# A change to a kernel

A Trainium2 kernel in Tile. Each change is traced through the code before it is run; then its result is given, and at the end why.

## The inputs

From the reference program:

~~~python
D_MODEL = 1024
BATCH = 1
SEQ = 512
DEPTH = 1
DEC_BATCH = 8
DEC_SEQ = 16
PAST_LEN = 1024
CHUNK = 64
A_GROUPS = 4
A_GDIM = 64
A_WIDTH = A_GROUPS * A_GDIM
SGU_LEN = 128
B_HEADS = 4
B_DK = 64
B_DV = 2 * B_DK
B_WIDTH = B_HEADS * B_DV
B_QK = B_HEADS * 2 * B_DK
QBLK = 128
C_HEADS = 4
C_DK = 64
C_DV = 64
C_WIDTH = C_HEADS * C_DV
CONV_W = 4
C_QKV = C_HEADS * (2 * C_DK + C_DV)
D_MIX = A_WIDTH + B_WIDTH + C_WIDTH
P_A = 2 * A_WIDTH
P_B = 2 * B_QK + B_WIDTH
P_C = C_QKV + C_WIDTH + 2 * C_HEADS
P_IN = P_A + P_B + P_C
PEER_HEADS = 8
PEER_NKEYS = 128
PEER_N = PEER_NKEYS * PEER_NKEYS
PEER_DQ = 256
PEER_TOPK = 16
PEER_BLOCK = 512
DN_ALPHA = (2 * DEPTH) ** 0.25
DN_BETA = (8 * DEPTH) ** -0.25
LN_EPS = 1e-5
kernel_name = "hybrid_stream_encoder_step"
_first_inputs = setup_inputs
_narrow_inputs = setup_inputs
~~~

The reference program's inputs, by name, type and shape:

~~~text
x_prompt: float32 [1, 512, 1024]
x_sample: float32 [8, 16, 1024]
cache_k: float32 [1, 8, 1024, 4, 128]
cache_v: float32 [1, 8, 1024, 4, 128]
state_gdn: float32 [1, 8, 4, 64, 64]
state_conv: float32 [1, 8, 3, 768]
c_prompt: float32 [1, 1024]
c_sample: float32 [8, 1024]
w_ada: float32 [1, 1024, 6144]
b_ada: float32 [1, 6144]
w_in: float32 [1, 1024, 3080]
sgu_ln_g: float32 [1, 4, 64]
sgu_ln_b: float32 [1, 4, 64]
sgu_w: float32 [1, 4, 128, 128]
sgu_b: float32 [1, 4, 128]
lam_q1: float32 [1, 64]
lam_k1: float32 [1, 64]
lam_q2: float32 [1, 64]
lam_k2: float32 [1, 64]
diff_norm_g: float32 [1, 128]
conv_w: float32 [1, 4, 768]
gdn_a_log: float32 [1, 4]
gdn_dt_bias: float32 [1, 4]
gdn_norm_g: float32 [1, 64]
w_out: float32 [1, 1024, 1024]
ln1_g: float32 [1, 1024]
ln1_b: float32 [1, 1024]
peer_wq: float32 [1, 1024, 2048]
peer_keys: float32 [1, 8, 2, 128, 128]
expert_u: float32 [1, 16384, 1024]
expert_v: float32 [1, 16384, 1024]
ln2_g: float32 [1, 1024]
ln2_b: float32 [1, 1024]
~~~

## The kernel

This version passes the check below. Parts that the changes do not touch are left out, as marked.

~~~python
import itertools
import math
from contextlib import ExitStack
import numpy as np
import concourse.bacc as bacc
import concourse.bass as bass
import concourse.tile as tile
from concourse import mybir
from concourse.bass_utils import run_bass_kernel_spmd
F32 = mybir.dt.float32
F32R = mybir.dt.float32r
BF16 = mybir.dt.bfloat16
U32 = mybir.dt.uint32
AF = mybir.ActivationFunctionType
ALU = mybir.AluOpType
AX = mybir.AxisListType
PSUM = bass.MemoryType.PSUM
DRAM = bass.MemoryType.DRAM
P = 128
D = 1024
NT = 5
NTOK = 640
NP = 512
NB = 8
TS = 16
PAST = 1024
NK = PAST + TS
ALPHA = 2.0 ** 0.25
EPS = 1e-5
LAM0 = 0.8 - 0.6 * math.exp(-0.3 * 0)
SLOPES = [2.0 ** (-2.0 * (h + 1)) for h in range(4)]
LEVELS = [1, 2, 4, 8, 16, 32]
NEG = -1e30
_C = {}
# ... lines 35 to 37 left out
    cols, parts, at = {}, [], 0
    def put(name, a):
        nonlocal at
        a = np.ascontiguousarray(a, np.float32).reshape(P, -1)
        cols[name] = (at, at + a.shape[1])
        parts.append(a)
        at += a.shape[1]
# ... lines 45 to 49 left out
    selp = np.zeros((P, P))
    sels = np.zeros((P, P))
# ... lines 52 to 74 left out
        same = (k // c) == (i // c)
# ... lines 76 to 85 left out
CST, COLS, NC_, NM_ = _consts()
def layout(I):
    f = lambda n: np.asarray(I[n])
    c = np.ascontiguousarray
    A = {}
# ... lines 91 to 95 left out
    same = ((r // 32)[:, None] == (i // 32)[None, :]) & ((r % TS)[:, None] == (i % 32)[None, :])
# ... lines 97 to 111 left out
    A["sgub"] = np.concatenate([bs, np.tile(bs[:TS], (NB, 1))], 1)
# ... lines 113 to 127 left out
OUTS = [
# ... lines 129 to 134 left out
def lanes(*gens):
    live = [[st, i, g, sc] for i, (g, st, sc) in enumerate(gens)]
    while live:
        live.sort(key=lambda r: (r[0], r[1]))
        r = live[0]
        try:
            c = next(r[2])
            r[0] += (1.0 if c is None else c) * r[3]
        except StopIteration:
            live.pop(0)
def body(tc, I, O, stop=None, dbg=None):
# ... lines 146 to 149 left out
    def T(pool, shape, tag, dt=F32, **kw):
        uid[0] += 1
        return pool.tile(list(shape), dt, tag=tag, name=f"{tag}_{uid[0]}", **kw)
    def pool(st, name, bufs=1, side="left"):
        return st.enter_context(tc.tile_pool(name=name, bufs=bufs, side=side, reuse_waits="tile"))
    def pspool(st, name):
        return st.enter_context(tc.tile_pool(name=name, bufs=1, space=PSUM, reuse_waits="tile"))
    def dump(name, ap, sl=None):
        if name in dbg:
            nc.sync.dma_start(out=dbg[name] if sl is None else dbg[name][sl], in_=ap)
    V, S, G, PE = nc.vector, nc.scalar, nc.gpsimd, nc.tensor
    def mm(out, lhsT, rhs, start=True, stop=True, **kw):
        PE.matmul(out, lhsT=lhsT, rhs=rhs, start=start, stop=stop, **kw)
    cp = pool(es, "cp")
    wk = pool(es, "wk", bufs=2)
    dp = es.enter_context(tc.tile_pool(name="dp", bufs=1, space=DRAM))
# ... lines 166 to 168 left out
    def C(name):
        a, b = COLS[name]
        return cst[:, a:b] if a < NC_ else mask[0][:, a - NC_:b - NC_]
    ident = C("ident")
    def transpose(out, in_):
        PE.transpose(out, in_, ident)
    def rsqrt(out, v, add, tag, mul=1.0):
        n = v.shape[1]
        x = T(wk, [P, n], f"rqx{tag}")
        V.tensor_scalar(out=x, in0=v, scalar1=add, scalar2=None, op0=ALU.add)
        y = T(wk, [P, n], f"rqy{tag}", U32)
        V.tensor_scalar(out=y, in0=x.bitcast(U32), scalar1=1, scalar2=None, op0=ALU.logical_shift_right)
        V.tensor_scalar(out=y, in0=y, scalar1=-1.0, scalar2=1597463007.0, op0=ALU.mult, op1=ALU.add)
        yf = y.bitcast(F32)
        a = T(wk, [P, n], f"rqa{tag}")
        for k in range(3):
            V.tensor_tensor(out=a, in0=yf, in1=yf, op=ALU.mult)
            V.scalar_tensor_tensor(out=a, in0=a, scalar=-0.5, in1=x, op0=ALU.mult, op1=ALU.mult)
            dst = out if k == 2 and mul == 1.0 else yf
            V.scalar_tensor_tensor(out=dst, in0=a, scalar=1.5, in1=yf, op0=ALU.add, op1=ALU.mult)
        if mul != 1.0:
            V.tensor_scalar(out=out, in0=yf, scalar1=mul, scalar2=None, op0=ALU.mult)
    def ln_norm(out, x, tag):
        st = T(wk, [P, 2, 6], tag + "st")
        for h in range(2):
            V.bn_stats(out=st[:, h, :], in_=x[:, h * 512:h * 512 + 512])
        mv = T(wk, [P, 2], tag + "mv")
        V.bn_aggr(out=mv, in_=st)
        rs = T(wk, [P, 1], tag + "rs")
        rsqrt(rs, mv[:, 1:2], EPS, tag)
        V.tensor_scalar(out=out, in0=x, scalar1=mv[:, 0:1], scalar2=rs, op0=ALU.subtract, op1=ALU.mult)
    def split(raw, hi, lo, e_lo):
        S.copy(out=hi, in_=raw)
        e_lo.tensor_tensor(out=lo, in0=raw, in1=hi.bitcast(F32), op=ALU.subtract)
    (y_p, y_s, nk_p, nv_p, ng_p, ncv_p, nk_s, nv_s, ng_s, ncv_s, nsgu) = O
    nk_out = [nk_p.rearrange("a b t h d -> (a b t) (h d)"), nk_s.rearrange("a b t h d -> (a b t) (h d)")]
    nv_out = [nv_p.rearrange("a b t h d -> (a b t) (h d)"), nv_s.rearrange("a b t h d -> (a b t) (h d)")]
    def tok_out(pair, t):
        return pair[0][t * P:(t + 1) * P, :] if t < 4 else pair[1]
    rw = pool(es, "rw")
# ... lines 209 to 214 left out
    def M(n):
        m_at[0] += n
        assert m_at[0] <= D
        return misc[:, m_at[0] - n:m_at[0]]
# ... lines 219 to 222 left out
    gm = {(2, 0): gm2[:, 0:512], (2, 1): gm2[:, 512:1024], (5, 0): gm5[:, 0:512], (5, 1): gm5[:, 512:1024]}
# ... lines 224 to 237 left out
    def yc(t, a, b):
        if t == 4:
            return ycs[:, a:b]
        return ya[:, t, a:b] if b <= 256 else ycp[t][:, a - 256:b - 256]
    def vtok(t, a, b):
        return vt[:, t, a:b] if t < 4 else vts.rearrange("p h d -> p (h d)")[:, a:b]
# ... lines 244 to 249 left out
    def xbuf(shape, dt=F32):
        uid[0] += 1
        t = rg.tile([P, D], F32, tag="x", name=f"x_{uid[0]}", bufs=3)
        n = int(np.prod(shape[1:]))
        v = t[0:shape[0], 0:n]
        if len(shape) == 3:
            v = v.rearrange("p (a b) -> p a b", a=shape[1])
        return v
    RAW = 8 * 264
    def load(ap):
        t = T(rg, [P, RAW], "raw", bufs=3)
        v = t[:, 0:ap.shape[1] * ap.shape[2]].rearrange("p (a b) -> p a b", a=ap.shape[1])
        nc.sync.dma_start(out=v, in_=ap)
        return v
    def modulate(put, xn, t, wsh, wsc, banks):
        for hf in range(2):
# ... lines 266 to 284 left out
    def fbank():
        return T(pp, [P, 512], "fp", bufs=3)
# ... lines 287 to 293 left out
    def ada_mm(pm, w, r):
        for g in range(4):
            mm(pm[32 * g:32 * g + 32, :], cT[:, 4 * r + g, :], w[:, g, :], r == 0, r == 1)
# ... lines 297 to 307 left out
        S.copy(out=ms, in_=pm)
# ... lines 309 to 316 left out
        V.tensor_scalar(out=modT[:, w4, half * 4:half * 4 + 4, :], in0=src,
                        scalar1=1.0 if which in (1, 4) else 0.0, scalar2=None, op0=ALU.add)
    def tail_off(gens):
        keep = []
        for g in gens:
            try:
                next(g)
                keep.append(g)
            except StopIteration:
                pass
        gens[:] = keep
    pend = []
    def x_tile(t):
        nc.sync.dma_start(out=xns[t], in_=I["x"][t * P:(t + 1) * P, :])
        ln_norm(xns[t], xns[t], "ln")
# ... lines 332 to 350 left out
    def split_w(raw):
        hi = T(rg, [P, RAW], "whi", F32R)
        lo = T(rg, [P, RAW], "wlo", F32R)
        n = raw.shape[1] * raw.shape[2]
        v = [x[:, 0:n].rearrange("p (a b) -> p a b", a=8) for x in (hi, lo)]
        split(raw, v[0], v[1], G)
        return v
    def unit_tok(w, t, n):
        pt = T(pp, [P, 512], "mm", bufs=4)
        r = slice(t * P, (t + 1) * P)
        k = 0
        for a, b in ((hTh, w[0]), (hTl, w[0]), (hTh, w[1])):
            for dc in range(8):
                mm(pt[:, 0:n], a[:, dc, r], b[:, dc, 0:n], k == 0, k == 23)
                k += 1
        return pt
    def unit_feat(w, c0):
        b2 = [T(pp, [P, 512], "mm", bufs=4) for _ in range(2)]
        k = 0
        for a, b in ((w[0], hTh), (w[0], hTl), (w[1], hTh)):
            for dc in range(8):
                for s in range(2):
                    mm(b2[s][:, 0:320], a[:, dc, c0:c0 + P], b[:, dc, 320 * s:320 * s + 320], k == 0, k == 23)
                k += 1
        return b2
    def f_z(pt, t, c):
        S.activation(zs[:, t, :], pt[:, 0:256], AF.Silu)
        V.tensor_copy(out=ab[:, t, :], in_=pt[:, 256:264])
        return
        yield
# ... lines 381 to 384 left out
        S.copy(out=pre[:, 3:323], in_=b2[0][:, 0:320])
        S.copy(out=pre[:, 323:515], in_=b2[1][:, 0:192])
        G.tensor_copy(out=prs[:, :, 0:3], in_=sconv[:, cc])
        S.copy(out=prs[:, :, 3:3 + TS], in_=b2[1][:, 192:320].rearrange("p (b t) -> p b t", b=NB))
        G.tensor_copy(out=tails[:, cc, 0:3], in_=pre[:, NP:NP + 3])
        G.tensor_copy(out=tails[:, cc, 3:27].rearrange("p (b t) -> p b t", b=NB), in_=prs[:, :, TS:TS + 3])
        cv = xbuf([P, NTOK])
        for src, dst in ((lambda j: pre[:, j:j + NP], cv[:, 0:NP]),
                         (lambda j: prs[:, :, j:j + TS], cv[:, NP:NTOK].rearrange("p (b t) -> p b t", b=NB))):
# ... lines 394 to 401 left out
        V.tensor_copy(out=qkv[:, 0:4, cc * P:(cc + 1) * P], in_=pt.rearrange("p (t c) -> p t c", t=4))
        S.copy(out=qkv[:, 4, cc * P:(cc + 1) * P], in_=pu[:, 0:P])
    def f_u(pt, t, c):
        S.activation(yc(t, 0, 256), pt[:, 0:256], AF.Gelu_apprx_tanh)
        return
        yield
# ... lines 408 to 411 left out
        st = T(wk, [P, 4, 6], "sgst")
        mv = T(wk, [P, 4, 2], "sgmv")
        rs = T(wk, [P, 4], "sgrs")
# ... lines 415 to 421 left out
        V.tensor_tensor(out=vg, in0=vg, in1=lng, op=ALU.mult)
        V.tensor_tensor(out=vg, in0=vg, in1=lnb, op=ALU.add)
# ... lines 424 to 434 left out
    def f_k(pt, t, c):
        kt = T(rg, [P, 256], "kt", bufs=3)
        S.copy(out=kt, in_=pt[:, 0:256])
        nc.scalar.dma_start(out=tok_out(nk_out, t)[:, 256 * c:256 * c + 256], in_=kt)
        yield
        pk = fbank()
        for h in range(2):
            transpose(pk[:, h * P:(h + 1) * P], kt[:, h * P:(h + 1) * P])
        dst = kT[:, 2 * c:2 * c + 2, t * P:(t + 1) * P] if t < 4 else kTs[:, 2 * c:2 * c + 2, :]
        V.tensor_copy(out=dst, in_=pk[:, 0:256].rearrange("p (h t) -> p h t", h=2))
    def f_v(pt, t, c):
        dst = vtok(t, 256 * c, 256 * c + 256)
        S.copy(out=dst, in_=pt[:, 0:256])
        nc.scalar.dma_start(out=tok_out(nv_out, t)[:, 256 * c:256 * c + 256], in_=dst)
        return
        yield
    def f_q(b2, h):
        S.activation(qT[:, h, 0:320], b2[0][:, 0:320], AF.Copy, scale=0.125)
        V.tensor_scalar(out=qT[:, h, 320:512], in0=b2[1][:, 0:192], scalar1=0.125, scalar2=None, op0=ALU.mult)
        V.tensor_scalar(out=qTs[:, h, :], in0=b2[1][:, 192:320], scalar1=0.125, scalar2=None, op0=ALU.mult)
        return
        yield
# ... lines 457 to 461 left out
    def fetch(i):
        if i < len(jobs):
            if jobs[i] == "ada":
                loaded[i] = [load(I["wada"][na[0], r]) for r in range(2)]
                na[0] += 1
            else:
                loaded[i] = load(I["w_z"] if jobs[i][0] == "z" else I["w_a"][jobs[i][0]])
    def prep(i):
        while i < len(jobs) and jobs[i] == "ada":
            i += 1
        if i < len(jobs) and i not in ready:
            ready[i] = split_w(loaded.pop(i))
# ... lines 474 to 479 left out
    def h_tile(t):
        hm = xbuf([P, 8, P])
        modulate(hm, xns[t], t, 0, 1, fbank)
        r = slice(t * P, (t + 1) * P)
        split(hm, hTh[:, :, r], hTl[:, :, r], V)
# ... lines 485 to 489 left out
        def bc4(ap):
            return ap.unsqueeze(1).to_broadcast([P, NT, 4])
# ... lines 492 to 494 left out
        V.tensor_tensor(out=xa, in0=ab[:, :, 0:4], in1=bc4(dtb), op=ALU.add)
        V.tensor_scalar(out=xm, in0=xa, scalar1=-1.0, scalar2=None, op0=ALU.mult)
        V.tensor_tensor(out=xm, in0=xm, in1=xa, op=ALU.max)
        S.activation(xe, xm, AF.Exp, scale=-1.0)
        V.tensor_scalar(out=xm, in0=xe, scalar1=2.0, scalar2=None, op0=ALU.add)
        V.reciprocal(out=xm, in_=xm)
        V.tensor_tensor(out=xe, in0=xe, in1=xm, op=ALU.mult)
        V.tensor_tensor(out=xm, in0=xe, in1=xe, op=ALU.mult)
        pol = T(wk, [P, NT, 4], "pol", bufs=1)
        V.tensor_scalar(out=pol, in0=xm, scalar1=1.0 / 17.0, scalar2=None, op0=ALU.mult)
        for q in (15, 13, 11, 9, 7, 5, 3):
            V.scalar_tensor_tensor(out=pol, in0=pol, scalar=1.0 / q, in1=xm, op0=ALU.add, op1=ALU.mult)
        V.scalar_tensor_tensor(out=pol, in0=pol, scalar=1.0, in1=xe, op0=ALU.add, op1=ALU.mult)
        V.tensor_scalar(out=xa, in0=xa, scalar1=0.0, scalar2=None, op0=ALU.max)
        V.scalar_tensor_tensor(out=xa, in0=pol, scalar=2.0, in1=xa, op0=ALU.mult, op1=ALU.add)
        ea = T(wk, [P, 4], "ea", bufs=1)
        S.activation(ea, alog, AF.Exp)
        V.tensor_scalar(out=ea, in0=ea, scalar1=-1.0, scalar2=None, op0=ALU.mult)
        V.tensor_tensor(out=g_all, in0=xa, in1=bc4(ea), op=ALU.mult)
        S.activation(beta, ab[:, :, 4:8], AF.Exp, scale=-1.0)
        V.tensor_scalar(out=beta, in0=beta, scalar1=1.0, scalar2=None, op0=ALU.add)
        V.reciprocal(out=beta, in_=beta)
        lq = T(wk, [P, 2, 64], "lq", bufs=1)
        V.tensor_tensor(out=lq, in0=small[:, 512:640].rearrange("p (a d) -> p a d", a=2),
                        in1=small[:, 640:768].rearrange("p (a d) -> p a d", a=2), op=ALU.mult)
        l2 = T(wk, [P, 2], "l2", bufs=1)
        V.tensor_reduce(out=l2, in_=lq, axis=AX.X, op=ALU.add)
        S.activation(l2, l2, AF.Exp)
        V.tensor_tensor(out=nlam, in0=l2[:, 1:2], in1=l2[:, 0:1], op=ALU.subtract)
        V.tensor_scalar(out=nlam, in0=nlam, scalar1=-LAM0, scalar2=None, op0=ALU.add)
        V.tensor_scalar(out=dng8, in0=dng, scalar1=1.0 - LAM0, scalar2=None, op0=ALU.mult)
# ... lines 526 to 566 left out
    for hf in range(2):
# ... lines 568 to 570 left out
        V.tensor_copy(out=tl[:, hf * 384:hf * 384 + 384], in_=pt[0:27, 0:384])
# ... lines 572 to 591 left out
    def attn_norm(pl, t, osb, sq):
        V.tensor_tensor(out=sq, in0=osb, in1=osb, op=ALU.mult)
        ss = T(wk, [P, 4], "oss")
        V.tensor_reduce(out=ss, in_=sq.rearrange("p (h d) -> p h d", h=4), axis=AX.X, op=ALU.add)
        V.tensor_scalar(out=ss, in0=ss, scalar1=1.0 / 128.0, scalar2=None, op0=ALU.mult)
        rs = T(wk, [P, 4], "ors")
        rsqrt(rs, ss, EPS, "at")
        for h in range(4):
            V.scalar_tensor_tensor(out=yc(t, 256 + h * P, 256 + (h + 1) * P), in0=osb[:, h * P:(h + 1) * P], scalar=rs[:, h:h + 1],
                                   in1=dng8, op0=ALU.mult, op1=ALU.mult)
    def attn_prompt(t, L):
        n = (t + 1) * P
        def bank():
            return T(pb, [P, 512], f"a{L}", bufs=2)
# ... lines 606 to 638 left out
    def h3(ap):
        return ap.rearrange("p (h d) -> p h d", d=64)
    def bch(ap, n=4):
        return ap.unsqueeze(2).to_broadcast([P, n, 64])
    def f4(x):
        return x.rearrange("p h i -> p (h i)")
    state_at = [0]
    def gdn(t, L):
        smp = t == 4
        A_, B_ = (C("A16"), C("B16")) if smp else (C("A64"), C("B64"))
        cm, nch = (C("cm16"), NB) if smp else (C("cm64"), 2)
        g, be = g_all[:, t, :], beta[:, t, :]
        def bank():
            return T(pb, [P, 512], f"g{L}", bufs=2)
        def W4(tag):
            return T(gp, [P, 4, P], tag + str(L))
        def W2(tag):
            return T(gp, [P, 256], tag + str(L))
# ... lines 657 to 705 left out
        pu = bank()
        for k, src in enumerate((qn, qg)):
            for p in range(2):
                transpose(pu[:, (2 * k + p) * P:(2 * k + p + 1) * P], src[:, p * P:(p + 1) * P])
# ... lines 710 to 721 left out
        V.tensor_tensor(out=f4(mt), in0=pm, in1=f4(gam), op=ALU.mult)
        xt = W4("S7")
        idb = ident.unsqueeze(1).to_broadcast([P, 4, P])
        V.tensor_tensor(out=xt, in0=mt, in1=C("L1").unsqueeze(1).to_broadcast([P, 4, P]), op=ALU.mult)
        V.tensor_tensor(out=xt, in0=idb, in1=xt, op=ALU.subtract)
        yield 0.9
        pq = bank()
# ... lines 729 to 734 left out
        def ct_for(i):
            if i < len(levels):
                cts[i] = W4("S2" if i % 2 else "S1")
                G.tensor_tensor(out=cts[i], in0=mt, in1=C(f"L{levels[i]}").unsqueeze(1).to_broadcast([P, 4, P]), op=ALU.mult)
        ct_for(0)
        yield 0.9
        px = bank()
        for h in range(4):
            transpose(px[:, h * P:(h + 1) * P], xt[:, h, :])
        x_ = W4("S4")
        S.copy(out=f4(x_), in_=px)
        yield 0.9
        for i, s in enumerate(levels):
            ct_for(i + 1)
            py = bank()
# ... lines 750 to 756 left out
            for h in range(4):
                mm(pz[:, h * P:(h + 1) * P], ysb[:, h, :], xt[:, h, :])
            if not last:
                pw = bank()
                for h in range(4):
                    mm(pw[:, h * P:(h + 1) * P], xt[:, h, :], ysb[:, h, :])
                V.tensor_tensor(out=f4(x_), in0=f4(x_), in1=pw, op=ALU.subtract)
            V.tensor_tensor(out=f4(xt), in0=f4(xt), in1=pz, op=ALU.subtract)
            yield 0.9 if last else 1.8
        pu2, pw2 = bank(), bank()
        for h in range(4):
            mm(pu2[:, h * 64:(h + 1) * 64], xt[:, h, :], vb[:, h * 64:(h + 1) * 64])
        for p in range(2):
            for par in range(2):
                h = 2 * p + par
                mm(pw2[64 * par:64 * par + 64, p * P:(p + 1) * P], kbg[:, h * 64:(h + 1) * 64], xt[:, h, :])
        u = W2("h1")
        S.copy(out=u, in_=pu2[:, 0:256])
        V.tensor_copy(out=wq_[:, :, 0, :], in_=pw2[:, 0:256].rearrange("p (a i) -> p a i", a=2))
        yield 1.5
        vn, oi = W2("h5"), W2("h6")
        if not smp:
            while state_at[0] < t:
                yield 0.5
            for c in range(2):
                r = slice(64 * c, 64 * c + 64)
                pws, po = bank(), bank()
                for p in range(2):
                    mm(pws[r, p * P:(p + 1) * P], wq_[:, p, 0, r], sbd[:, p, :])
                for p in range(2):
                    mm(po[r, p * P:(p + 1) * P], wq_[:, p, 1, r], sbd[:, p, :])
                V.tensor_tensor(out=vn[r, :], in0=u[r, :], in1=pws[r, 0:256], op=ALU.subtract)
                S.copy(out=oi[r, :], in_=po[r, 0:256])
                yield 0.8
                pst = bank()
                for p in range(2):
                    mm(pst[:, p * P:(p + 1) * P], kd[r, p * P:(p + 1) * P], vn[r, p * P:(p + 1) * P])
                for p in range(2):
                    for par in range(2):
                        q = slice(64 * par, 64 * par + 64)
                        V.scalar_tensor_tensor(out=sbd[q, p, q], in0=sbd[q, p, q], scalar=egl[q, c, 2 * p + par:2 * p + par + 1],
                                               in1=pst[q, p * P + 64 * par:p * P + 64 * par + 64], op0=ALU.mult, op1=ALU.add)
# ... lines 799 to 801 left out
        else:
            pws = bank()
            pv = pws.rearrange("p (a k b t) -> p a k b t", a=2, k=2, b=NB)
            for p in range(2):
                for par in range(2):
                    q = slice(64 * par, 64 * par + 64)
                    wv = wq_[q, p].rearrange("p k (b t) -> p k b t", b=NB)
                    for b in range(NB):
                        mm(pv[q, p, :, b, :], ssm[q, p, b, :], wv[:, :, b, :])
            wsb = W4("S1")
            V.tensor_copy(out=f4(wsb), in_=pws)
            yield 2
# ... lines 814 to 821 left out
            for p in range(2):
# ... lines 823 to 829 left out
                for par in range(2):
                    q = slice(64 * par, 64 * par + 64)
                    V.tensor_tensor(out=ssm[q, p], in0=ssm[q, p], in1=egl[q, :, 2 * p + par].unsqueeze(2).to_broadcast([64, NB, 64]), op=ALU.mult)
                yield 0.1
# ... lines 834 to 845 left out
        G.tensor_tensor(out=h3(zg), in0=h3(zs[:, t, :]), in1=gng.unsqueeze(1).to_broadcast([P, 4, 64]), op=ALU.mult)
        sq = f4(W4("S1"))
        V.tensor_tensor(out=sq[:, 0:256], in0=o, in1=o, op=ALU.mult)
        s4 = T(wk, [P, 4], f"gos{L}")
        V.tensor_reduce(out=s4, in_=h3(sq[:, 0:256]), axis=AX.X, op=ALU.add)
        V.tensor_scalar(out=s4, in0=s4, scalar1=1.0 / 64.0, scalar2=None, op0=ALU.mult)
        r4 = T(wk, [P, 4], f"gor{L}")
        rsqrt(r4, s4, EPS, f"go{L}")
        V.tensor_tensor(out=h3(o), in0=h3(o), in1=bch(r4), op=ALU.mult)
        V.tensor_tensor(out=yc(t, 768, 1024), in0=o, in1=zg, op=ALU.mult)
        yield 0.9
    def chain(*gens):
        for g in gens:
            yield from g
    lanes((chain(gdn(0, 0), gdn(2, 0)), 0, 1 / 55.0), (chain(gdn(4, 1), gdn(1, 1), gdn(3, 1)), 0.02, 1 / 75.0),
          (chain(attn_prompt(3, 0), attn_prompt(0, 0)), 0.05, 1 / 22.0), (chain(attn_prompt(2, 1), attn_prompt(1, 1)), 0.05, 1 / 22.0))
    for p in range(2):
        for par in range(2):
            q = slice(64 * par, 64 * par + 64)
            nc.scalar.dma_start(out=ng_p[0, 0, 2 * p + par], in_=sbd[q, p, q])
            nc.scalar.dma_start(out=ng_s[0, :, 2 * p + par].rearrange("b d e -> d b e"), in_=ssm[q, p])
    bx.close()
    px_.close()
    if stop == "b":
        dump("ycat", ya, (slice(None), slice(0, 4), slice(0, 256)))
        for t in range(4):
            dump("ycat", ycp[t][:, 0:768], (slice(None), t, slice(256, 1024)))
        dump("ycat", ycs[:, 0:256], (slice(None), 4, slice(0, 256)))
        dump("ycat", ycs[:, 768:1024], (slice(None), 4, slice(768, 1024)))
        rx.close(); es.close(); return
    x1d = T(dp, [NTOK, D], "x1d")
    dn = pool(es, "dn")
    h2h = T(dn, [P, 8, NP], "h2h", F32R)
# ... lines 879 to 881 left out
    def bank(tag):
        return T(pc, [P, 512], tag, bufs={"mm": 2, "sa": 3, "tp": 2, "so": 1}[tag])
    def lnp_load(pl, k, tag):
        t = T(pl, [P, D], tag, bufs=1)
        nc.scalar.dma_start(out=t, in_=I["lnp"][k:k + 1, :].partition_broadcast(P).rearrange("p a n -> p (a n)"))
        return t
    def gate_rows(pl, which, sm, tag):
        g = T(pl, [P, D], tag, bufs=1)
        for hf in range(2):
            pg = bank("tp")
            mm(pg, C(sm), gm[(which, hf)])
            S.copy(out=g[:, hf * 512:hf * 512 + 512], in_=pg)
        return g
    class Out:
        def __init__(self, st, side, name, tiles):
            self.p = pool(st, name, bufs=len(tiles), side=side)
            self.tiles = tiles
            self.rr = {}
        def rows(self):
            self.g1, self.b1 = (lnp_load(self.p, k, f"lnp{k}") for k in range(2))
        def gate(self):
            self.gt = gate_rows(self.p, 2, "selp" if self.tiles[0] < 4 else "sels", "gate1")
        def product(self, ts, tags):
            wo = []
            for cc in range(8):
                w = T(self.p, [P, D], "wo", bufs=4)
                nc.sync.dma_start(out=w, in_=I["w_out"][cc])
                wo.append(w)
            yT, xt = {}, {}
            for t in ts:
                xt[t] = T(self.p, [P, D], "xt")
                nc.sync.dma_start(out=xt[t], in_=I["x"][t * P:(t + 1) * P, :])
            for t in ts:
                yT[t] = T(self.p, [P, 8, P], "yT")
                for hf in range(2):
                    pt = bank("tp")
                    for k in range(4):
                        c0 = (4 * hf + k) * P
                        transpose(pt[:, k * P:(k + 1) * P], yc(t, c0, c0 + P))
                    (V.tensor_copy if hf else S.copy)(out=yT[t][:, 4 * hf:4 * hf + 4, :].rearrange("p c t -> p (c t)"), in_=pt)
                yield 1.7
            py = {t: [bank(tg), bank(tg)] for t, tg in zip(ts, tags)}
            for cc in range(8):
                for t in ts:
                    for hf in range(2):
                        mm(py[t][hf], yT[t][:, cc, :], wo[cc][:, hf * 512:hf * 512 + 512], cc == 0, cc == 7)
            for t in ts:
                rr = T(self.p, [P, D], "rr")
                for hf in range(2):
                    V.tensor_tensor(out=rr[:, hf * 512:hf * 512 + 512], in0=py[t][hf],
                                    in1=self.gt[:, hf * 512:hf * 512 + 512], op=ALU.mult)
                self.rr[t] = (rr, xt[t])
            yield 6.8 * len(ts)
        def norms(self, t):
            rr, xt = self.rr[t]
            V.scalar_tensor_tensor(out=rr, in0=xt, scalar=ALPHA, in1=rr, op0=ALU.mult, op1=ALU.add)
            ln_norm(rr, rr, "ln")
            V.tensor_tensor(out=rr, in0=rr, in1=self.g1, op=ALU.mult)
            V.tensor_tensor(out=xt, in0=rr, in1=self.b1, op=ALU.add)
            nc.scalar.dma_start(out=x1d[t * P:(t + 1) * P, :], in_=xt)
            ln_norm(rr, xt, "ln")
        def feat(self, t, hm):
            modulate(hm, self.rr[t][0], t, 2, 3, lambda: bank("tp"))
    b2 = ExitStack()
    sp = pool(b2, "sp")
    cx = ExitStack()
    oc = Out(cx, "right", "oc", [0, 1])
    oc.rows()
    oc.gate()
    qbd = T(sp, [P, NB, 4, 2, TS], "qbd")
    V.memset(qbd, 0.0)
    for m in range(2):
        q = slice(64 * m, 64 * m + 64)
        V.tensor_copy(out=qbd[q, :, :, m, :], in_=qTs[q].rearrange("p h (b t) -> p b h t", b=NB))
    csel = T(sp, [P, 2, P], "csel")
# ... lines 957 to 960 left out
    def attn_sample():
        ck, cv = {}, {}
        def fetch_k(b):
            for h in range(4):
                ck[b, h] = T(ac, [P, PAST], "acc", bufs=4)
                nc.sync.dma_start(out=ck[b, h], in_=I["ckT"][b, h])
        def fetch_v(b):
            for c in range(4):
                cv[b, c] = T(sp, [P, 2, 512], "cv", bufs=3)
                nc.sync.dma_start(out=cv[b, c], in_=I["cv"][b, c])
            vn = T(sp, [TS, 512], "vnk")
            nc.sync.dma_start(out=vn, in_=vtok(4, 0, 512)[b * TS:(b + 1) * TS, :])
            cv[b] = vn
        def scores(b):
# ... lines 975 to 980 left out
            s = T(sp, [P, NK], "s", bufs=2)
            mx = T(wk, [P, 3], "mxs")
            for c, (a, e) in enumerate(((0, 512), (512, 1024), (1024, NK))):
                V.tensor_tensor_reduce(out=s[:, a:e], in0=pss[c][:, 0:e - a], in1=als[:, a:e], scale=1.0, scalar=NEG,
                                       op0=ALU.add, op1=ALU.max, accum_out=mx[:, c:c + 1])
            nm = T(wk, [P, 2], "nms")
            V.tensor_reduce(out=nm[:, 0:1], in_=mx, axis=AX.X, op=ALU.max, negate=True)
            S.activation(s, s, AF.Exp, bias=nm[:, 0:1], accum_out=nm[:, 1:2])
            r = T(wk, [P, 2], "rs_s")
            V.reciprocal(out=r[:, 0:1], in_=nm[:, 1:2])
            V.tensor_tensor(out=r[:, 1:2], in0=r[:, 0:1], in1=nlam, op=ALU.mult)
# ... lines 992 to 995 left out
        def weights(s, cb):
            aT = T(sp, [P, 9, P], "aT")
            for c0 in (0, 4):
                pa = bank("sa")
                for c in range(4):
                    mm(pa[:, c * P:(c + 1) * P], s[:, (c0 + c) * P:(c0 + c + 1) * P], cb)
                S.copy(out=aT[:, c0:c0 + 4, :].rearrange("p c k -> p (c k)"), in_=pa)
            pa = bank("sa")
            mm(pa[0:TS, 0:P], s[:, PAST:NK], cb)
            S.copy(out=aT[0:TS, 8, :], in_=pa[0:TS, 0:P])
            return aT
        def values(b, aT):
            po = bank("so")
            for c in range(9):
                for h in range(4):
                    hs = slice(h * P, (h + 1) * P)
                    if c < 8:
                        mm(po[32 * h:32 * h + 32, 0:P], aT[:, c, 32 * h:32 * h + 32], cv[b, c // 2][:, c % 2, hs], c == 0, False)
                    else:
                        mm(po[32 * h:32 * h + 32, 0:P], aT[0:TS, c, 32 * h:32 * h + 32], cv[b][:, hs], False, True)
            ot = T(sp, [P, P], "ot", bufs=2)
            S.copy(out=ot, in_=po[:, 0:P])
            for h in range(4):
                nc.scalar.dma_start(out=osm[b * TS:(b + 1) * TS, h * P:(h + 1) * P], in_=ot[32 * h:32 * h + TS, :])
# ... lines 1020 to 1034 left out
    def h2_tile(t):
        hm = T(oc.p, [P, 8, P], "hm", bufs=1)
        oc.feat(t, hm)
        r = slice(t * P, (t + 1) * P)
        split(hm, h2h[:, :, r], h2l[:, :, r], G)
    def c_prompt():
# ... lines 1041 to 1059 left out
    def late(g, n):
        for k, c in enumerate(g):
            yield c
    lanes((c_prompt(), 0, 1.0), (gen_s, 52.0, 1.0)) if False else None
    cg = c_prompt()
    for _ in range(5):
        next(cg)
    lanes((cg, 0, 1.0), (itertools.islice(gen_s, 4), 6, 1.0))
    cx.close()
    rx.close()
# ... lines 1070 to 1073 left out
    gx = ExitStack()
    gq = pool(gx, "gq", side="right")
    scs = T(gq, [P, 16, P], "scs")
    gates = T(gq, [P, 4, P], "gates")
    i1f = T(gq, [P, 4, P], "i1f")
    i2f = T(gq, [P, 4, P], "i2f")
    iob = T(gq, [P, 16, 8], "iob", BF16)
    dx = ExitStack()
    qp = pool(dx, "qp", bufs=2, side="right")
    keysT = T(qp, [P, 16, P], "keysT", bufs=1)
    nc.sync.dma_start(out=keysT, in_=I["keysT"])
    V.tensor_copy(out=iob, in_=C("iota")[:, 0:16].unsqueeze(2).to_broadcast([P, 16, 8]))
    LOW = -3.0e38
    def top16(pl, vals, idx, src, n, tag):
        V.max(out=vals[:, 0:8], in_=src)
        V.max_index(out=idx[:, 0:8], in_max=vals[:, 0:8], in_values=src)
        rest = T(pl, [P, n], tag, bufs=2)
        V.match_replace(out=rest, in_to_replace=vals[:, 0:8], in_values=src, imm_value=LOW)
        V.max(out=vals[:, 8:16], in_=rest)
        V.max_index(out=idx[:, 8:16], in_max=vals[:, 8:16], in_values=rest)
    class Select:
        def __init__(self, pl, nt, eq):
            self.p, self.nt, self.eq = pl, nt, eq
            self.tib = T(pl, [P, nt, 2, 16, 8], "tib", BF16, bufs=1)
            self.bs = T(pl, [P, nt, 8, 16], "bs", bufs=1)
            self.bc = T(pl, [P, nt, 8, 16], "bc", U32, bufs=1)
        def half(self, k, sc):
            if k == 0:
                self.tv = T(self.p, [P, self.nt, 2, 16], "tv", bufs=2)
                self.ti = T(self.p, [P, self.nt, 2, 16], "ti", U32, bufs=2)
            for t in range(self.nt):
                top16(self.p, self.tv[:, t, k, :], self.ti[:, t, k, :], sc(t), P, "rest1")
                yield t
        def best(self, h):
            nt, tv = self.nt, self.tv
            V.tensor_copy(out=self.tib[:, :, :, :, h], in_=self.ti)
            cand = T(self.p, [P, nt, 80], "cand", bufs=1)
            for dst, a, b in ((cand[:, :, 0:16], tv[:, :, 0, 0:1].to_broadcast([P, nt, 16]), tv[:, :, 1, :]),
                              (cand[:, :, 72:80], tv[:, :, 0, 8:16], tv[:, :, 1, 0:1].to_broadcast([P, nt, 8]))):
                V.tensor_tensor(out=dst, in0=a, in1=b, op=ALU.add)
            V.tensor_tensor(out=cand[:, :, 16:72].rearrange("p t (a b) -> p t a b", a=7),
                            in0=tv[:, :, 0, 1:8].unsqueeze(3).to_broadcast([P, nt, 7, 8]),
# ... lines 1116 to 1119 left out
        def decode(self, t, gate_o, i1_o, i2_o):
# ... lines 1121 to 1132 left out
            pf = T(self.p, [P, P], "pf", bufs=1)
            sh = lambda x: x.rearrange("p (s h) -> p h s", h=8)
            V.tensor_copy(out=sh(kf), in_=ku)
            V.tensor_copy(out=sh(pf), in_=bc)
# ... lines 1137 to 1146 left out
            yield
            for k, dst in enumerate((i1_o, i2_o)):
                eq = self.eq()
                V.tensor_tensor(out=eq, in0=ab_[:, k, :].rearrange("p (s h) -> p s h", h=8).unsqueeze(2).to_broadcast([P, 16, 16, 8]),
                                in1=iob.unsqueeze(1).to_broadcast([P, 16, 16, 8]), op=ALU.is_equal)
                V.tensor_tensor(out=eq, in0=eq, in1=self.tib[:, t, k].unsqueeze(1).to_broadcast([P, 16, 16, 8]), op=ALU.mult)
                for n in (8, 4, 2):
                    V.tensor_tensor(out=eq[:, :, 0:n, :], in0=eq[:, :, 0:n, :], in1=eq[:, :, n:2 * n, :], op=ALU.add)
                V.tensor_tensor(out=dst.rearrange("p (s h) -> p s h", h=8), in0=eq[:, :, 0, :], in1=eq[:, :, 1, :], op=ALU.add)
                yield
    sel = Select(qp, 4, lambda: T(qp, [P, 16, 16, 8], "eq", BF16, bufs=1))
    def wq_load(j, n):
        w = T(qp, [P, 8, P], "wqr", bufs=2)
        nc.sync.dma_start(out=w, in_=I["wq"][j])
        return w
    def d_prompt():
        nextw = wq_load(0, 0)
        pend = None
        for j in range(17):
            if j < 16:
# ... lines 1167 to 1180 left out
                yield 5.1
            if pend is not None:
                jj, q0 = pend
                pt = bank("tp")
# ... lines 1185 to 1187 left out
                S.copy(out=sc.rearrange("p t k -> p (t k)"), in_=pt)
                for _ in sel.half(jj % 2, lambda t: sc[:, t, :]):
                    pass
                if jj % 2:
# ... lines 1192 to 1196 left out
    def c_sample():
        sx = ExitStack()
        oc2 = Out(sx, "left", "oc2", [4])
        oc2.rows()
        oc2.gate()
        yield 1.7
        yield from oc2.product([4], ["sa"])
# ... lines 1204 to 1206 left out
        yield 1.7
        for hf in range(2):
            pt = bank("sa")
            for k in range(4):
                transpose(pt[:, k * P:(k + 1) * P], h2T[:, 4 * hf + k, :])
            S.copy(out=h2s[:, hf * 512:hf * 512 + 512], in_=pt)
        sx.close()
        yield 1.7
    def tail_sample():
        yield from gen_s
        b2.close()
        yield from c_sample()
    lanes((d_prompt(), 0, 1 / 96.0), (tail_sample(), 0, 1 / 85.0))
    def d_sample():
        for j in range(16):
# ... lines 1222 to 1229 left out
            mm(pt[:, 0:P], qt, keysT[:, j, :])
            S.copy(out=scs[:, j, :], in_=pt[:, 0:P])
            yield 0.2
    def d_decode():
        for t in range(4):
            for _ in sel.decode(t, gates[:, t, :], i1f[:, t, :], i2f[:, t, :]):
                yield 7
    lanes((d_sample(), 0, 1.0), (d_decode(), 0, 1.0))
    if stop == "k":
        for k, v in (("gates", gates), ("i1f", i1f), ("i2f", i2f)):
            dump(k, v, (slice(None), slice(0, 4)))
        dump("h2T", h2T, (slice(None), slice(None), slice(512, 640)))
        dump("scs", scs)
        dx.close(); gx.close(); es.close(); return
    dx.close()
    NG = 32
    gd_ = T(dp, [NG, P, 16, 4, 32], "gdense")
    eu = pool(es, "eu")
    def u_load(n):
        w = T(eu, [P, 8, P], "ur", bufs=2)
        nc.sync.dma_start(out=w, in_=I["uT"][n])
        return w
    def u_split(w):
        hi = T(eu, [P, 8, P], "uh", F32R, bufs=2)
        lo = T(eu, [P, 8, P], "ul", F32R, bufs=2)
        split(w, hi, lo, G)
        return hi, lo
    def u_block(n, u, ga):
        pa = bank("mm")
        k = 0
        for a, b in ((u[0], h2h), (u[0], h2l), (u[1], h2h)):
            for dc in range(8):
                mm(pa, a[:, dc, :], b[:, dc, :], k == 0, k == 23)
                k += 1
        S.activation(ga, pa, AF.Gelu_apprx_tanh)
    uls, uhs, gas = {}, {}, {}
    PRE = 5
    pre = [T(ac, [P, 2, NP], "acc", bufs=4) for _ in range(3)]
    def prefill():
        uls[0] = u_load(0)
        uls[1] = u_load(1)
        uhs[0] = u_split(uls[0])
        yield 5
        for n in range(PRE):
            uls[n + 2] = u_load(n + 2)
            uhs[n + 1] = u_split(uls[n + 1])
            gas[n] = pre[n // 2][:, n % 2, :]
            u_block(n, uhs[n], gas[n])
            yield 5
    tx = ExitStack()
    tp = pool(tx, "tp", bufs=2, side="right")
    def table():
        for t in range(4):
            pt = bank("tp")
            for k, src in enumerate((i1f, i2f, gates)):
                transpose(pt[:, k * P:(k + 1) * P], src[:, t, :])
            sm = T(tp, [P, 3, P], "slots")
            S.copy(out=sm.rearrange("p k t -> p (k t)"), in_=pt[:, 0:384])
            iot = C("iota").unsqueeze(1).to_broadcast([P, 4, P])
            def slot(k, c):
                return sm[:, k, c:c + 4].unsqueeze(2).to_broadcast([P, 4, P])
            for c in range(4):
                stg = T(tp, [P, P, 32], "stg")
                for n0 in range(0, 32, 4):
# ... lines 1294 to 1298 left out
                    V.tensor_tensor(out=o2, in0=iot, in1=slot(1, col), op=ALU.is_equal)
                    pg = bank("sa")
                    for n in range(4):
                        mm(pg[:, n * P:(n + 1) * P], o2[:, n, :], o1[:, n, :])
                    S.copy(out=stg[:, :, n0:n0 + 4].rearrange("p i n -> p n i"), in_=pg.rearrange("p (n i) -> p n i", n=4))
                    yield 1
                nc.sync.dma_start(out=gd_[:, :, 4 * t + c].rearrange("g e i n -> e g (i n)"),
                                  in_=stg.rearrange("p (g i) n -> p g (i n)", g=NG))
    lanes((table(), 0, 1 / 128.0), (prefill(), 0, 1 / 31.0))
    tx.close()
    ex = ExitStack()
    ep = pool(ex, "ep", side="right")
    facc = T(rw, [P, D], "ycs")
    gs4 = T(gq, [P, 4, P], "gates")
    gs, act_s = gs4[:, 0, :], gs4[:, 1, :]
    ids = T(ep, [P, P], "ids", U32)
    V.memset(facc, 0.0)
    def gather(tab, s):
        r = T(rw, [P, D], "rows", bufs=3)
        G.indirect_dma_start(out=r, out_offset=None, in_=tab, in_offset=bass.IndirectOffsetOnAxis(ap=ids[:, s:s + 1], axis=0))
        return r
    def sample_select():
        sel = Select(ep, 1, lambda: T(ep, [P, 16, 16, 8], "vr", BF16, bufs=2))
        for h in range(8):
            for k in range(2):
                for _ in sel.half(k, lambda t: scs[:, 2 * h + k, :]):
                    yield
            for _ in sel.best(h):
                yield
        i1s, i2s = (T(gq, [P, 4, P], n)[:, 0, :] for n in ("i1f", "i2f"))
        for _ in sel.decode(0, gs, i1s, i2s):
            yield
        V.scalar_tensor_tensor(out=i1s, in0=i1s, scalar=128.0, in1=i2s, op0=ALU.mult, op1=ALU.add)
        V.tensor_copy(out=ids, in_=i1s)
    fetched = []
    nslot = [0]
    def issue(to):
        while nslot[0] < min(to, 2 * P):
            k, s = divmod(nslot[0], P)
            fetched.append((k, s, gather(I["v"] if k else I["u"], s)))
            nslot[0] += 1
    def consume():
        for k, s, r in fetched:
            if k == 0:
                V.tensor_tensor_reduce(out=r, in0=r, in1=h2s, scale=1.0, scalar=0.0, op0=ALU.mult, op1=ALU.add,
                                       accum_out=act_s[:, s:s + 1])
                if s == P - 1:
                    S.activation(act_s, act_s, AF.Gelu_apprx_tanh)
                    V.tensor_tensor(out=act_s, in0=act_s, in1=gs, op=ALU.mult)
            else:
                V.scalar_tensor_tensor(out=facc, in0=r, scalar=act_s[:, s:s + 1], in1=facc, op0=ALU.mult, op1=ALU.add)
        fetched.clear()
    def v_load(n):
        w = T(ep, [P, D], "vr", bufs=2)
        nc.sync.dma_start(out=w, in_=I["v"][n * P:(n + 1) * P, :])
        return w
    def v_split(w):
        hi = T(ep, [P, D], "vh", F32R, bufs=5)
        lo = T(ep, [P, D], "vl", F32R, bufs=5)
        split(w, hi, lo, V)
        return hi, lo
    ws, vls, vs = {}, {}, {}
    gts = {}
    def gt_load(g):
        gts[g] = T(rw, [P, 16, 4, 32], "gt")
        nc.sync.dma_start(out=gts[g], in_=gd_[g])
    def gate_block(n):
        ga = gas.pop(n)
        V.tensor_tensor(out=ga.rearrange("p (c n) -> p c n", c=16), in0=ga.rearrange("p (c n) -> p c n", c=16),
                        in1=gts[n // 4][:, :, n % 4, :], op=ALU.mult)
        wh = T(ep, [P, NP], "wh", F32R, bufs=5)
        wl = T(ep, [P, NP], "wl", F32R, bufs=5)
        split(ga, wh, wl, V)
        ws[n] = (wh, wl)
    NBLK = 128
    obanks = itertools.cycle(["sa", "tp", "sa", "tp", "sa", "so"])
    acc = []
    def out_group(g, order, after=None):
        first = g == 0
        if first:
            acc.extend(T(ac, [P, D], "acc", bufs=4) for _ in range(4))
        for t in range(4):
            for hf in range(2):
                po = bank(next(obanks))
                k = 0
                for n in range(4 * g, 4 * g + 4):
                    for a, b in ((0, 0), (0, 1), (1, 0)):
                        mm(po, ws[n][a][:, t * P:(t + 1) * P], vs[n][b][:, hf * 512:hf * 512 + 512], k == 0, k == 11)
                        k += 1
                dst = acc[t][:, hf * 512:hf * 512 + 512]
                if first:
                    S.copy(out=dst, in_=po)
                else:
                    V.tensor_tensor(out=dst, in0=dst, in1=po, op=ALU.add)
            if after is not None:
                after(t)
    gt_load(0)
    vls[0] = v_load(0)
    vls[1] = v_load(1)
    ssel = sample_select()
    S0, S1 = 9, 124
    def u_step(n):
        if n + 2 < NBLK:
            uls[n + 2] = u_load(n + 2)
        if n + 1 < NBLK:
            uhs[n + 1] = u_split(uls.pop(n + 1))
        gas[n] = T(ep, [P, NP], "ga", bufs=2)
        u_block(n, uhs.pop(n), gas[n])
    def v_step(n):
        if n + 1 < NBLK and n + 1 not in vls:
            vls[n + 1] = v_load(n + 1)
        vs[n] = v_split(vls.pop(n))
    mx_ = ExitStack()
    mx_.enter_context(tc.manual_schedule())
    for n in range(4):
        gate_block(n)
        v_step(n)
    gt_load(1)
    gate_block(4)
    u_step(PRE)
    out_group(0, None)
    gate_block(PRE)
    v_step(4)
    v_step(5)
    for n in range(PRE + 1, NBLK):
        consume()
        u_step(n)
        gate_block(n)
        if n < S0:
            for _ in itertools.islice(ssel, 10):
                pass
        if n % 4 == 0:
            out_group(n // 4 - 1, None)
        if n % 4 == 3 and n + 1 < NBLK:
            gt_load(n // 4 + 1)
        v_step(n)
        if n >= S0:
            issue(int(2 * P * min(1.0, (n + 1 - S0) / (S1 - S0))))
    consume()
    yo = y_p.rearrange("a t d -> (a t) d")
    ys = y_s.rearrange("b t d -> (b t) d")
    g2 = T(rw, [P, D], "rows", bufs=3)
    b2_ = T(rw, [P, D], "rows", bufs=3)
    for k, r in ((2, g2), (3, b2_)):
        nc.scalar.dma_start(out=r, in_=I["lnp"][k:k + 1, :].partition_broadcast(P).rearrange("p a n -> p (a n)"))
    def rows_of(sm):
        g = T(eu, [P, D], "ur", bufs=2)
        for hf in range(2):
            pg = bank("mm")
            mm(pg, C(sm), gm[(5, hf)])
            S.copy(out=g[:, hf * 512:hf * 512 + 512], in_=pg)
        return g
    def final(t, f, gate):
        xt = T(ep, [P, D], "vr", bufs=2)
        nc.sync.dma_start(out=xt, in_=x1d[t * P:(t + 1) * P, :])
        V.tensor_tensor(out=f, in0=f, in1=gate, op=ALU.mult)
        V.scalar_tensor_tensor(out=f, in0=xt, scalar=ALPHA, in1=f, op0=ALU.mult, op1=ALU.add)
        ln_norm(f, f, "ln")
        V.tensor_tensor(out=f, in0=f, in1=g2, op=ALU.mult)
        V.tensor_tensor(out=f, in0=f, in1=b2_, op=ALU.add)
        nc.sync.dma_start(out=yo[t * P:(t + 1) * P, :] if t < 4 else ys, in_=f)
    gate_p = rows_of("selp")
    final(4, facc, rows_of("sels"))
    out_group(NG - 1, None, lambda t: final(t, acc[t], gate_p))
    mx_.close()
    ex.close()
    gx.close()
    es.close()
def kernel(**inputs):
    A = layout(inputs)
    nc = bacc.Bacc("TRN2", target_bir_lowering=False, num_devices=1)
    arrays, I = {}, {}
    for n, a in A.items():
        arrays[f"in_{n}_dram"] = a
        I[n] = nc.dram_tensor(f"in_{n}_dram", a.shape, mybir.dt.from_np(a.dtype), kind="ExternalInput").ap()
    O = [nc.dram_tensor(f"out_{i}_dram", s, F32, kind="ExternalOutput").ap() for i, (_, s) in enumerate(OUTS)]
    with tile.TileContext(nc) as tc:
        body(tc, I, O)
    r = run_bass_kernel_spmd(nc, [arrays], core_ids=[0])
    return tuple(r.results[0][f"out_{i}_dram"] for i in range(len(OUTS)))
~~~

## The check

Each version is built for the chip and then run in the instruction-level simulator with its race detector on. The run must end, and the outputs must be finite and agree with the reference within bounds. A version can fail by a data race, a semaphore race, a deadlock, NaN or inf, wrong values, a read of memory that it has not written, or a refusal by the build. The simulator fills memory that was never written with NaN and refuses most reads of bytes that still belong to an earlier tile. Tile gives a tile its slot at its first write; tiles of one tag take their slots in the order in which the code first writes them, while other ready work may be reordered; a deadlock over slots is found when the kernel is built.

## Change 1, to the kernel above

~~~diff
--- before.py
+++ after.py
@@ -1373,7 +1373,7 @@
     NBLK = 128
     obanks = itertools.cycle(["sa", "tp", "sa", "tp", "sa", "so"])
     acc = []
-    def out_group(g, order, after=None):
+    def out_group(g, after=None):
         first = g == 0
         if first:
             acc.extend(T(ac, [P, D], "acc", bufs=4) for _ in range(4))
@@ -1388,15 +1388,17 @@
                 dst = acc[t][:, hf * 512:hf * 512 + 512]
                 if first:
                     S.copy(out=dst, in_=po)
-                else:
-                    V.tensor_tensor(out=dst, in0=dst, in1=po, op=ALU.add)
+                    continue
+                if after is not None:
+                    V.tensor_tensor(out=po, in0=po, in1=fin["p"][:, hf * 512:hf * 512 + 512], op=ALU.mult)
+                V.tensor_tensor(out=dst, in0=dst, in1=po, op=ALU.add)
             if after is not None:
                 after(t)
     gt_load(0)
     vls[0] = v_load(0)
     vls[1] = v_load(1)
     ssel = sample_select()
-    S0, S1 = 9, 124
+    S0, S1 = 13, 124
     def u_step(n):
         if n + 2 < NBLK:
             uls[n + 2] = u_load(n + 2)
@@ -1416,50 +1418,78 @@
     gt_load(1)
     gate_block(4)
     u_step(PRE)
-    out_group(0, None)
+    out_group(0)
     gate_block(PRE)
     v_step(4)
     v_step(5)
+    def base(t):
+        xt = fin["x"][:, t % 2, :]
+        nc.sync.dma_start(out=xt, in_=x1d[t * P:(t + 1) * P, :])
+        f = acc[t] if t < 4 else facc
+        V.tensor_tensor(out=f, in0=f, in1=fin["p" if t < 4 else "s"], op=ALU.mult)
+        V.scalar_tensor_tensor(out=f, in0=xt, scalar=ALPHA, in1=f, op0=ALU.mult, op1=ALU.add)
+    def final_a(t):
+        f = acc[t] if t < 4 else facc
+        st = T(wk, [P, 2, 6], "fst")
+        mv = T(wk, [P, 2], "fmv")
+        rs = T(wk, [P, 1], "frs")
+        nb = T(wk, [P, 1], "fnb")
+        for h in range(2):
+            V.bn_stats(out=st[:, h, :], in_=f[:, h * 512:h * 512 + 512])
+        V.bn_aggr(out=mv, in_=st)
+        rsqrt(rs, mv[:, 1:2], EPS, "f")
+        V.scalar_tensor_tensor(out=nb, in0=mv[:, 0:1], scalar=-1.0, in1=rs, op0=ALU.mult, op1=ALU.mult)
+        for h in range(2):
+            r = slice(h * 512, h * 512 + 512)
+            S.activation(f[:, r], f[:, r], AF.Identity, bias=nb, scale=rs)
+    def final_b(t, engines):
+        f = acc[t] if t < 4 else facc
+        dst = y_p.rearrange("a t d -> (a t) d")[t * P:(t + 1) * P, :] if t < 4 else y_s.rearrange("b t d -> (b t) d")
+        for h, e in enumerate(engines):
+            r = slice(h * 512, h * 512 + 512)
+            e.tensor_tensor(out=f[:, r], in0=f[:, r], in1=fin["g"][:, r], op=ALU.mult)
+            e.tensor_tensor(out=f[:, r], in0=f[:, r], in1=fin["b"][:, r], op=ALU.add)
+            nc.sync.dma_start(out=dst[:, r], in_=f[:, r])
+    def final(t):
+        final_a(t)
+        final_b(t, (G, V) if t == 3 else (G, G))
+    fin = {}
+    def final_rows():
+        fin["x"] = T(gq, [P, 2, D], "scs")
+        for k, n in ((2, "g"), (3, "b")):
+            fin[n] = T(rw, [P, D], "rows", bufs=3)
+            nc.sync.dma_start(out=fin[n], in_=I["lnp"][k:k + 1, :].partition_broadcast(P).rearrange("p a n -> p (a n)"))
+        for n, sm in (("p", "selp"), ("s", "sels")):
+            fin[n] = T(eu, [P, D], "ur", bufs=2)
+            for hf in range(2):
+                pg = bank("mm")
+                mm(pg, C(sm), gm[(5, hf)])
+                S.copy(out=fin[n][:, hf * 512:hf * 512 + 512], in_=pg)
     for n in range(PRE + 1, NBLK):
         consume()
         u_step(n)
         gate_block(n)
         if n < S0:
-            for _ in itertools.islice(ssel, 10):
+            for _ in itertools.islice(ssel, 4):
                 pass
         if n % 4 == 0:
-            out_group(n // 4 - 1, None)
+            out_group(n // 4 - 1)
         if n % 4 == 3 and n + 1 < NBLK:
             gt_load(n // 4 + 1)
         v_step(n)
         if n >= S0:
             issue(int(2 * P * min(1.0, (n + 1 - S0) / (S1 - S0))))
-    consume()
-    yo = y_p.rearrange("a t d -> (a t) d")
-    ys = y_s.rearrange("b t d -> (b t) d")
-    g2 = T(rw, [P, D], "rows", bufs=3)
-    b2_ = T(rw, [P, D], "rows", bufs=3)
-    for k, r in ((2, g2), (3, b2_)):
-        nc.scalar.dma_start(out=r, in_=I["lnp"][k:k + 1, :].partition_broadcast(P).rearrange("p a n -> p (a n)"))
-    def rows_of(sm):
-        g = T(eu, [P, D], "ur", bufs=2)
-        for hf in range(2):
-            pg = bank("mm")
-            mm(pg, C(sm), gm[(5, hf)])
-            S.copy(out=g[:, hf * 512:hf * 512 + 512], in_=pg)
-        return g
-    def final(t, f, gate):
-        xt = T(ep, [P, D], "vr", bufs=2)
-        nc.sync.dma_start(out=xt, in_=x1d[t * P:(t + 1) * P, :])
-        V.tensor_tensor(out=f, in0=f, in1=gate, op=ALU.mult)
-        V.scalar_tensor_tensor(out=f, in0=xt, scalar=ALPHA, in1=f, op0=ALU.mult, op1=ALU.add)
-        ln_norm(f, f, "ln")
-        V.tensor_tensor(out=f, in0=f, in1=g2, op=ALU.mult)
-        V.tensor_tensor(out=f, in0=f, in1=b2_, op=ALU.add)
-        nc.sync.dma_start(out=yo[t * P:(t + 1) * P, :] if t < 4 else ys, in_=f)
-    gate_p = rows_of("selp")
-    final(4, facc, rows_of("sels"))
-    out_group(NG - 1, None, lambda t: final(t, acc[t], gate_p))
+        if n == NBLK - 3:
+            final_rows()
+            base(4)
+            base(1)
+        if n == NBLK - 2:
+            base(0)
+            base(3)
+            base(2)
+    final_a(4)
+    final_b(4, (G, G))
+    out_group(NG - 1, final)
     mx_.close()
     ex.close()
     gx.close()
~~~

### Trace

1. Hunks in order.
- `out_group` loses `order`. After group 0 it may scale `po` by `fin["p"]` in PSUM, then add it into `acc`.
- `S0` goes from 9 to 13, and the `ssel` slice from 10 to 4.
- New helpers are `base`, `final_a`, `final_b`, `final` and `final_rows`, with tags `fst`, `fmv`, `frs`, `fnb`, `rq?f` (`wk`), `scs` (`gq`), `rows` (`rw`), `ur` (`eu`) and banks `mm`.
- `final_rows` and `base(4)`, `base(1)` run at n = 125. `base(0)`, `base(3)`, `base(2)` run at n = 126.
- The trailing `consume()` and the old epilogue go. `final_a(4)`, `final_b(4, ...)` and `out_group(NG - 1, final)` follow the loop.

2. Does the PSUM edit obey the operand rules? `V.tensor_tensor(out=po, in0=po, in1=fin["p"]...)` has one PSUM input, one SBUF input and a 4-byte PSUM output. The Trainium skill's PSUM page allows VectorE at most one PSUM tensor input and requires 4-byte writes, so this is legal. The bank is complete by then: the matmul with k == 11 precedes it, and Tile orders accesses to the one tile. Input and output share the same addresses one for one.

3. Is the arithmetic the same? Formerly f = ALPHA·x + gate·(sum of 32 groups). At n = 124, `out_group(30)` runs, so groups 0 to 30 are in `acc`. `base(t)` then gives gate·acc + ALPHA·x, and group 31 adds gate·po. The sum agrees. Group 0 takes `continue`, and `after` is None there, so skipping the tail of the inner loop changes nothing. For the norm, `nb` = -mean·rs, and Identity computes rs·f + nb, which is (f - mean)·rs. The stats are taken before the in-place activation writes.

4. Is `facc` complete when `base(4)` reads it? At n = 13, `issue(int(256·1/111))` = 2 gathers. At n = 68 the count is int(256·56/111) = 129. At n = 123, (124-13)/111 = 1.0, giving 256. `consume()` at the top of n = 124 folds in the last ones, and at n = 125 `fetched` is empty. The dropped trailing `consume()` therefore had nothing left to take.

5. Does `ssel` finish before the first gather? Trips n = 6 to 12 make 7·4 = 28 `next` calls, against 30 before. Per head the printed yields are two from `half`, plus those of `best`, whose yields lie in left-out lines. `decode` shows one plus two, with other lines left out. With one yield in `best` the count is 24 + 3 = 27, and the 28th call runs `V.tensor_copy(out=ids, in_=i1s)`. The total rests partly on unseen lines, so it stays open, though 28 fits exactly.

6. Are the reused tags free? `scs` was [P, 16, 128], 8192 bytes per partition; [P, 2, 1024] is the same. Its last reader is `sel.half`, finished by n = 12. `rows` has 3 slots, and all gather tiles were consumed at n = 124, so `g` and `b` have room. The halves of `fin["x"]` are used as 0 (t=4), 1 (t=1), 0, 1, 0, and each reuse is an ordinary tracked write after read inside one tile.

7. Next `ur`, `bufs=2`: who holds the two slots when `final_rows` runs at the end of n = 125? `u_step(n)` does `uls[n + 2] = u_load(n + 2)` and then `u_split(uls.pop(n + 1))`.
- n = 6: load 8 uses the slot of 6, split at n = 5; then 7 is split and its slot is free. At the end of the trip one slot holds 8, unread.
- n = 124: load 126, split 125. At the end 126 is unread.
- n = 125: 127 < 128, so load 127 takes 125's slot, and 126 is split. At the end 127 is unread and one slot is free.
- n = 126: no load, and `u_split(uls.pop(127))` reads the block loaded at n = 125.

8. `final_rows` is called at `n == NBLK - 3`, that is 125, and asks for two `ur` tiles. `fin["p"]` takes the slot of 126, freed by its split. `fin["p"]` stays live until `out_group(NG - 1, final)`, after the loop. `fin["s"]` then needs the other slot, which holds `ur` 127. That tile is released only when both its readers are done: `S.copy(out=hi, in_=raw)` and G's subtract in `split`, written one trip later.

9. Could later work overtake? The loop is inside `mx_.enter_context(tc.manual_schedule())`, which by its name keeps the written order; its body is not printed. On the ScalarE queue the copy into `fin["s"]` comes first and waits for the release. The release needs the `S.copy` of split 127, further down the same queue, and the skill describes ScalarE as strict FIFO. That closes a cycle: copy into `fin["s"]` → release of `ur` 127 → split 127 → behind the copy. If ready work could still be moved ahead, split 127 needs only its load and the `uh`/`ul` slots of 125 (free after `u_block(125)`), so the cycle would open. It therefore depends on the written order being kept.

10. A contrast with the unchanged code: `decode` uses tag `vr` at n = 12 while `vls[12]` is unread. Its first `eq` takes the free slot, dies within its own trip, and the second can take that slot again. No such early death exists for `fin["p"]`. The old epilogue called `rows_of` after the loop, when split 127 was already written, so both slots were free.

11. Remaining places. `pg = bank("mm")` has two banks: `p` uses and frees two, and `s` takes two that wait on the stuck copy. GpSimd in `final_b` touches only SBUF. `fin["g"]` and `fin["b"]` are written by DMA at n = 125, before the first read. `final_a(4)` reads `facc` after `base(4)`.

12. Weighing: the arithmetic, the gather counts and the PSUM edit close. The `ssel` count carries a small doubt from unseen yields. The third live claim on two `ur` slots at n = 125 is met at build time, before any value is produced. The forecast is a slot deadlock found by the build, with a remaining chance that the scheduler moves split 127 forward.

Verdict before the run: it deadlocks (chance of passing: 10 in 100).

### Result

The version deadlocked.

~~~text
DeadlockException: Deadlock detected!
Tile ur_3826_19869 (needed by I-19872, InstTensorCopy from kernel.py::1467) is waiting for a slot of tag 'ur' of pool 'eu' (bufs=2); all of that tag's slots are held by ur_3810_19813, ur_3823_19862.
Tile mm_3832_19887 (needed by I-19888, InstMatmult from kernel.py::162) is waiting for a slot of tag 'mm' of pool 'psc' (bufs=2); all of that tag's slots are held by mm_3827_19870, mm_3828_19873.
If the tiles on a line above must be live at the same time, raise bufs= for their tag or give some of them another tag.
  line 1505, in kernel: with tile.TileContext(nc) as tc:
~~~

## Trying a fix

Step 8 found this. `ur_3826` is `fin["s"]`; `ur_3810` is block 127's unread load, `ur_3823` is `fin["p"]`. `mm_3827` and `mm_3828` hold `s`'s products, so `u_block(126)`'s `mm_3832` waits too. The repair must let `s` die before `p` claims a slot.

~~~diff
--- before.py
+++ after.py
@@ -1460,5 +1460,5 @@
             fin[n] = T(rw, [P, D], "rows", bufs=3)
             nc.sync.dma_start(out=fin[n], in_=I["lnp"][k:k + 1, :].partition_broadcast(P).rearrange("p a n -> p (a n)"))
-        for n, sm in (("p", "selp"), ("s", "sels")):
+        for n, sm in (("s", "sels"), ("p", "selp")):
             fin[n] = T(eu, [P, D], "ur", bufs=2)
             for hf in range(2):
@@ -1466,4 +1466,6 @@
                 mm(pg, C(sm), gm[(5, hf)])
                 S.copy(out=fin[n][:, hf * 512:hf * 512 + 512], in_=pg)
+            if n == "s":
+                base(4)
     for n in range(PRE + 1, NBLK):
         consume()
@@ -1482,5 +1484,4 @@
         if n == NBLK - 3:
             final_rows()
-            base(4)
             base(1)
         if n == NBLK - 2:
~~~

`s` takes the slot freed by block 126. Its only reader, the multiply in `base(4)`, is now written before `p`, so `p` inherits that slot while 127 stays until its split. ScalarE's copy into `p` waits only for earlier VectorE work, and no `ur` load follows 127. `fin["x"]` exists before `base(4)`. The remaining risk is the exact `ssel` count of 28, which rests on left-out yields, and anything in the new epilogue that the deadlock hid. Chance of passing: 88 in 100.

The patched version passed the check.

The run confirms that `s` can die before `p` claims its slot, and that no second deadlock or `ssel` shortfall lay behind; the patched version was not run on a chip. The patch cures the fault and keeps the change; the copies into `p` now follow `base(4)`'s multiply. The try's "The repair must let `s` die before `p` claims a slot" is too strict: the message also names a higher `bufs` or another tag, and the rows could be written after split 127. The forecast's "waits only for earlier VectorE work" is false: each copy also waits for its `mm(pg, C(sm), gm[(5, hf)])`. No other printed place needs the mend.

## Why change 1 failed

The check's slot rule decides: a tile keeps its slot until its last reader is done, and a new tile of the tag waits at its first write. It comes from the check's text and the build's message. Before the change, `rows_of` ran after the loop, when split 127 was already written, so both `ur` slots could be released without anything later in the order. After it, the first write of `fin["s"]` stands at n = 125, where `fin["p"]` and block 127 hold both slots; the split that would free 127 is written at n = 126, behind that write, and the last readers of `fin["p"]` are written later still.

On a chip. The build stops while the instructions are being ordered, so no program exists and nothing reaches a chip.

The trace in hindsight. The forecast of a deadlock was right. Steps 7 to 9 decided it, and step 11's two banks "that wait on the stuck copy" appear in the message. Step 9 left open whether split 127 could move ahead, since `manual_schedule` is not printed; the result shows that it did not get through. Step 5 rested on unseen yields of `best` and `decode`; the patched version keeps the slice of 4 and `S0` = 13 and passes, so that count did no harm. Step 10 put `decode` at n = 12, which rests on the same unseen yields; nothing turned on it.

To carry over. When long-lived tiles are moved into a loop under a tag that a prefetch also uses, count the live tiles at that line: a prefetched tile whose readers are written later still holds its slot, here one of two.
